# A change to a kernel

A Trainium2 kernel in raw Bass. Each change is traced through the code before it is run; then its result is given, and at the end why.

## The inputs

From the reference program:

~~~python
D_MODEL = 1024
BATCH = 1
SEQ = 256
DEPTH = 4
N_MIXERS = 3
N_A = (DEPTH + 2) // 3
N_B = (DEPTH + 1) // 3
N_C = DEPTH // 3
EPS = 1e-6
GM_CHUNK = 128
GM_GROUPS = 8
GM_INNER = 2 * D_MODEL
GM_GROUP_DIM = GM_INNER // GM_GROUPS
MLA_HEADS = 8
MLA_Q_RANK = D_MODEL // 4
MLA_KV_RANK = D_MODEL // 8
MLA_NOPE = 128
MLA_ROPE = 64
MLA_V = 128
ROPE_THETA = 10000.0
ATTN_BLOCK = 128
HG_HEADS = 8
HG_DK = 128
HG_DV = D_MODEL // HG_HEADS
HG_CHUNK = 64
FF_DIM = 2816
CONV_W = 3
DEPTH_2 = 2
D_MIX = D_MODEL
GROUP_DIM = 64
W_A = D_MIX // 4
W_SSD = D_MIX // 2
W_CONF = D_MIX - W_A - W_SSD
A_CONV = 3
SSD_HEAD_DIM = 64
SSD_HEADS = W_SSD // SSD_HEAD_DIM
SSD_GROUPS = 2
SSD_STATE = 128
SSD_CONV = 4
SSD_CHUNK = 128
SSD_XBC = W_SSD + 2 * SSD_GROUPS * SSD_STATE
CONF_KERNEL = 31
IN_COLS = 3 * W_A + W_SSD + SSD_XBC + SSD_HEADS + 2 * W_CONF
D_FF = ((8 * D_MODEL // 3 + 127) // 128) * 128
N_EXPERTS = 8
TOP_K = 2
D_FF_EXPERT = 7 * D_MODEL // 2
MOE_BLOCK = 128
EPS_2 = 1e-5
def setup_inputs(seed=0):
    out = dict(first_inputs(seed))
    for name, value in second_inputs(seed + 1).items():
        if name != "x":
            out[name + "_2"] = value
    return out
def setup_inputs(seed=0):
    import zlib
    import numpy as np
    out = dict(_drawn_inputs(seed))
    spreads = {}
    factors = {'conf_ln_g_2': 3.507,
     'conf_ln_b_2': 4.223,
     'norm_final_2': 8.125,
     'mla_q_norm_g': 3.006,
     'ssd_norm_w_2': 3.172,
     'norm_ffn_2': 2.934}
    for name, (base, spread) in spreads.items():
        noise = np.random.default_rng([zlib.crc32(name.encode()), seed]).standard_normal(out[name].shape)
        drawn = base * np.exp(spread * noise) if base else spread * noise
        out[name] = __import__('jax').numpy.asarray(drawn.astype(out[name].dtype))
    for name, factor in factors.items():
        out[name] = (out[name] * factor).astype(out[name].dtype)
    return out
~~~

## The kernel

This version passes the check below. Parts that the changes do not touch are left out, as marked.

~~~python
from contextlib import ExitStack
import concourse.bass as bass
from concourse import mybir
import numpy as np
F32 = mybir.dt.float32
I32 = mybir.dt.int32
ALU = mybir.AluOpType
ACT = mybir.ActivationFunctionType
AX_X = mybir.AxisListType.X
P = 128
TOK = 256
D = 1024
KD = D // P
DEPTH, DEPTH_2 = 4, 2
# ... lines 15 to 17 left out
GM_INNER, GM_GROUPS = 2048, 8
# ... lines 19 to 26 left out
EXPERTS, EF = 8, 3584
KE = EF // P
UNIT = 32
RANK_UNITS = [4, 3, 3, 3, 3, 3, 2]
RANKS = len(RANK_UNITS)
LOOP_UNITS = 2
MORE = [(0, 128), (0, 192), (1, 96), (1, 160), (1, 224), (2, 96), (2, 160), (3, 96), (4, 96), (6, 64)]
ENTRIES = EXPERTS + len(MORE)
UP_CHUNKS = [(4, 512), (4, 512), (4, 512), (2, 256)]
UP_SLOTS, DOWN_SLOTS = 14, 7
SLOTS = UP_SLOTS + DOWN_SLOTS
SLOT = 4096
LEVELS = [128, 64, 32, 16, 8, 4, 2, 1]
NEG = -1e30
RING = 4
SLAB_TILES = 16
ADA_TILES = 6 * D // P
# ... lines 44 to 49 stand in the diff
    "hg_in": (16, 16), "hg_o": (4, 16), "ff_up": (KF, 16), "ff_down": (16, KF // 2),
    "hy_in": (11, 16), "hy_out": (4, 16), "sw_up": (KF, 16), "sw_down": (16, KF // 2),
# ... lines 52 to 54 left out
    for kind, i in stages:
# ... lines 56 to 73 left out
def column_layout():
# ... lines 75 to 83 left out
    ]:
        at[name] = n
# ... lines 86 to 95 stand in the diff
        self.seen = {}
        self.made = 0
    def tick(self):
        self.made += 1
        return self.sem
    def own(self, eng):
        eng.wait_ge(self.sem, self.made)
    def wait(self, eng, n=1):
        self.seen[eng] = self.seen.get(eng, 0) + n
        eng.wait_ge(self.sem, self.seen[eng])
    def now(self, eng):
        return self.seen.get(eng, 0)
    def skip(self, eng, n):
        self.seen[eng] = self.seen.get(eng, 0) + n
def build(nc, ins, out, stages=STAGES):
# ... lines 111 to 115 left out
    with ExitStack() as ctx:
        def sb(name, shape, dt=F32):
            return ctx.enter_context(nc.sbuf_tensor(name, shape, dt))
        def sem(name):
            return ctx.enter_context(nc.semaphore(name))
        ring = sb("ring", [P, RING, SLAB_TILES * P])
        X = sb("X", [P, KD, TOK])
        H = sb("H", [P, KD, TOK])
        T = sb("T", [P, KD, TOK])
        C = sb("C", [P, 4, 2, TOK])
        A = sb("A", [P, 32, TOK])
        B = sb("B", [P, 64, TOK])
        R = sb("R", [P, TOK])
        S = sb("S", [P, 2, TOK])
        dg = sb("dg", [P, 2, P])
        U = sb("U", [P, KD, TOK + 4])
        dtw = sb("dtw", [P, KD * UNIT])
        posi = sb("posi", [P, TOK], I32)
        rt = sb("rt", [P, 6, 2, EXPERTS])
        vec = sb("vec", [P, NCOL])
        con = sb("con", [P, NCONST])
        mod = sb("mod", [P, DEPTH * 48])
        cact = sb("cact", [P, D])
        acol = sb("acol", [P, KD])
        gcol = sb("gcol", [P, KD])
        eps = sb("eps", [P, 2])
        wsbs = sb("wsbs", [P, 2 * GM_GROUPS * P])
        small = sb("small", [P, 64])
# ... lines 144 to 146 left out
        ps = [ctx.enter_context(nc.psum_tensor(f"ps{i}", [P, 512], F32)) for i in range(8)]
        ident = con[:, CONST["ident"]:CONST["ident"] + P]
        tri = con[:, CONST["tri"]:CONST["tri"] + P]
        negm = con[:, CONST["neg"]:CONST["neg"] + P]
        ones = con[:, CONST["ones"]:CONST["ones"] + P]
        fold = con[:, CONST["fold"]:CONST["fold"] + P]
        mean = con[:, CONST["mean"]:CONST["mean"] + P]
        ones_wide = con[:, CONST["ones"]:CONST["ones"] + TOK]
        def V(name, i=0, n=1):
            return vec[:, COL[name] + i:COL[name] + i + n]
        def sel(h):
            return con[:, CONST["sel"] + h * P:CONST["sel"] + (h + 1) * P]
# ... lines 159 to 169 stand in the diff
        slab_done = sem("slab_done")
        pe_done = Count(sem("pe_done"))
# ... lines 172 to 175 left out
        act_done = Count(sem("act_done"))
        act_pe = Count(sem("act_pe"))
        dve_act = Count(sem("dve_act"))
        dve_pe = Count(sem("dve_pe"))
        h_ready = Count(sem("h_ready"))
        sq_ready = Count(sem("sq_ready"))
        stat_done = Count(sem("stat_done"))
# ... lines 183 to 190 left out
        root_done = Count(sem("root_done"))
        diag_made = Count(sem("diag_made"))
        spread_done = Count(sem("spread_done"))
# ... lines 194 to 205 left out
        side_copied = sem("side_copied")
        side_added = sem("side_added")
        put_done = sem("put_done")
        y_done = sem("y_done")
        last_squared = sem("last_squared")
        eps_ready = sem("eps_ready")
        sv_free = Count(sem("sv_free"))
        att_free = sem("att_free")
        hg_squared = Count(sem("hg_squared"))
        hg_gated = Count(sem("hg_gated"))
# ... lines 216 to 218 left out
        def norm_of(kind, i):
            fresh = kind == "final_2" or (kind, i) == ("gmlp", 0)
            if kind == "final_2":
                return fresh, None, COL["norm_final_2"], None, None
            if kind in ("hybrid", "swiglu", "moe"):
                return fresh, None, COL["norm_mix_2" if kind == "hybrid" else "norm_ffn_2"] + i * KD, None, None
            m = i * 48 + (24 if kind == "ffn" else 0)
            return fresh, m, COL["ffn_g" if kind == "ffn" else "mix_g"] + i * KD, m + KD, m + 2 * KD
# ... lines 227 to 263 left out
        flat_c = C[:, :, :, :].rearrange("p a b t -> p (a b t)")
# ... lines 265 to 292 left out
        before, total = {}, dict(freed)
# ... lines 294 to 301 left out
        before["moe"] = total
# ... lines 303 to 315 stand in the diff
                src = ins["w_" + name]
                s = 0
                if name == "hy_in":
                    sp.wait_ge(slab_done, g0 - RING)
                    sp.dma_start(dtw[:, :], ins["w_dt"][use]).then_inc(dt_ready, 16)
# ... lines 321 to 331 stand in the diff
                        for b in range(RING):
                            g = g0 + s + b
                            sp.wait_ge(slab_done, i * RING + (g - RING + 1))
# ... lines 335 to 340 stand in the diff
                    sp.dma_start(ring[:, g % RING, 0:tiles * P], src[use * n + t])\
                      .then_inc(w_ready[g % RING], 16)
            def expert(r, e):
                for n in range(SLOTS):
# ... lines 345 to 348 left out
                    if not isinstance(need, int) or need > 0:
                        sp.wait_ge(moe_used, need)
                    src = ins["w_moe_up"][e * UP_SLOTS + n] if n < UP_SLOTS else \
                        ins["w_moe_down"][e * DOWN_SLOTS + (n - UP_SLOTS)]
                    sp.dma_start(slot_of[b], src).then_inc(moe_ready[b], 16)
            sp.wait_ge(slab_done, slabs_before_moe)
            sp.wait_ge(plan_ready, 1)
            for r in range(RANKS):
                expert(r, sp.value_load(plan_i[0:1, r:r + 1], min_val=0, max_val=EXPERTS - 1))
            sp.wait_ge(plan_ready, 2)
            end = sp.value_load(plan_i[0:1, ENTRIES:ENTRIES + 1], min_val=EXPERTS, max_val=ENTRIES)
            with sp.Fori(RANKS, end) as r:
                expert(r, sp.value_load(plan_i[0:1, bass.ds(r, 1)], min_val=0, max_val=EXPERTS - 1))
            h_ready.wait(sp, h_total - KD)
            for m in range(4):
                h_ready.wait(sp, 2)
                sp.dma_start(out[:, 2 * m:2 * m + 2, :], H[:, 2 * m:2 * m + 2, :]).then_inc(out_done, 16)
# ... lines 366 to 372 stand in the diff
                buf, ready, _ = ada_place(q)
                pool.dma_start(buf, ins["w_ada"][ADA_FIRST + q]).then_inc(ready, 16)
            for i in range(DEPTH - 1):
                pool.wait_ge(slab_done, first_slab[("ff_up", i)])
                for n in range(ADA_TILES):
                    q = ADA_LATE + i * ADA_TILES + n
                    if n >= ADA_DEEP:
                        pool.wait_ge(ada_used, ADA_FIRST + q - ADA_DEEP + 1)
                    buf, ready, _ = ada_place(q)
                    pool.dma_start(buf, ins["w_ada"][ADA_FIRST + q]).then_inc(ready, 16)
        @block.tensor
        def _(pe):
# ... lines 385 to 391 stand in the diff
            def bank_wait(sec, m, r=0):
                _, who = bank_uses(sec[0])
                pe.wait_ge({"act": free_act, "dve": free_dve}[who], r + (before[sec][who] + m - 3))
            def pair(bank, slot, src, n=TOK):
# ... lines 396 to 400 left out
            def pair_as_made(bank, slot):
                for j in range(2):
                    for k in range(KD):
                        if j == 0:
                            h_ready.wait(pe)
                        last = mm(bank[:, j * TOK:(j + 1) * TOK], ring[:, slot, k * 256 + j * P:k * 256 + j * P + P],
                                  H[:, k, :], start=(k == 0), stop=(k == KD - 1))
                return last
            def first_product(sec, shifted, sums):
                g0 = first_slab[sec]
                n = TOK + 1 if shifted else TOK
                slab_wait(g0)
# ... lines 413 to 470 left out
            def gemm_out(sec, src, tile_wait=None):
                g0 = first_slab[sec]
                for m in range(4):
# ... lines 474 to 478 left out
                    for j in range(2):
                        bank = ps[7][:, 0:TOK] if m == 3 and j else ps[m][:, j * TOK:(j + 1) * TOK]
                        for k in range(KD):
                            if tile_wait is not None and m == 0 and j == 0:
# ... lines 483 to 492 left out
            def token_sums(col, tiles, wait=lambda n: None, bank=6):
                for n, tile in enumerate(tiles):
                    wait(n)
                    for t in range(2):
                        last = mm(ps[bank][:, col + t:col + t + 1], tile[:, t * P:(t + 1) * P], mean[:, 0:1],
                                  start=n + t == 0, stop=n == len(tiles) - 1 and t == 1)
                return last
            def last_sums(m):
                for k in (2 * m, 2 * m + 1):
                    for t in range(2):
                        last = mm(ps[5][:, t:t + 1], U[:, k, t * P:(t + 1) * P], mean[:, 0:1],
                                  start=k + t == 0, stop=k == KD - 1 and t == 1)
                return last
            def spread_roots():
                diag_made.wait(pe)
                for t in range(2):
                    last = mm(ps[6][:, (2 + t) * P:(3 + t) * P], ones, dg[:, t, :], start=True, stop=True)
                last.then_inc(spread_done.sem, 1)
            def summed(bank=6):
                token_sums(0, [S[:, 0, :], T[:, 7, :]], lambda n: sq_ready.wait(pe), bank).then_inc(stat_done.sem, 1)
            def norm(kind, i):
                _, shift, _, _, _ = norm_of(kind, i)
                if kind == "moe":
                    return
# ... lines 517 to 528 stand in the diff
            def two_norms():
                def sums():
                    token_sums(0, [S[:, 0, :], T[:, 7, :]], lambda n: sq_ready.wait(pe))
                    sq_ready.wait(pe)
                    token_sums(2, [S[:, 1, :], T[:, 6, :]]).then_inc(stat_done.sem, 1)
                first_product(("hy_in", 0), False, sums)
            def gmlp(i):
# ... lines 536 to 545 stand in the diff
                        for k in range(KD):
# ... lines 547 to 553 stand in the diff
                for half in range(2):
                    last = mm(ps[4 + half][:, :], ones, wsbs[:, half * 512:half * 512 + 512], start=True, stop=True)
                last.then_inc(pe_done.sem, 1)
                for m in range(GM_GROUPS + 1, 2 * GM_GROUPS):
                    slab_wait(g0 + m)
                    bank_wait(sec, m)
                    pair(ps[m % 4], (g0 + m) % RING, H).then_inc(slab_done, 1)
# ... lines 561 to 576 left out
                gemm_deep(("gm_out", j), A, KG, 1, product_wait)
            def ffn(i):
# ... lines 579 to 584 left out
            def mla(i):
# ... lines 586 to 588 left out
                token_sums(2, [B[:, 2, :]]).then_inc(pe_done.sem, 1)
# ... lines 590 to 834 left out
            def moe(_):
# ... lines 836 to 884 left out
                def scatter(r, loop=False):
                    for m in range(4):
# ... lines 887 to 895 left out
                        last.then_inc(side_done, 1)
                        if loop and m:
                            pe.wait_ge(last_squared, r * 4 + m)
                            last_sums(m - 1)
                def expert(r, hg, loop):
                    nu = units(r)
                    n = 0
                    for c, (slots, width) in enumerate(UP_CHUNKS):
# ... lines 904 to 957 left out
                for r in range(RANKS):
                    if r:
                        pe.wait_ge(side_copied, r * 3 + 1)
                    expert(r, gathered[r % 2], False)
                pe.wait_ge(plan_ready, 2)
                end = pe.value_load(plan_i[0:1, ENTRIES:ENTRIES + 1], min_val=EXPERTS, max_val=ENTRIES)
                ends.append(end)
                with pe.Fori(RANKS, end) as r:
                    pe.wait_ge(side_copied, r * 3 + 2)
                    expert(r, gathered[RANKS % 2], True)
            pe.wait_ge(con_ready, 16)
            run({"norm": norm, "two_norms": two_norms, "ada": lambda _: None, "gmlp": gmlp, "ffn": ffn, "mla": mla, "hgrn": hgrn,
                 "hybrid": hybrid, "swiglu": swiglu, "moe": moe})
        @block.scalar
        def _(act):
            af = nc.scalar.activation
            def step(ins):
                ins.then_inc(act_step.tick(), 1)
                act_step.own(act)
            first = S[:, :, :].rearrange("p a t -> p (a t)")
            def evac(sec, func, dst):
# ... lines 979 to 998 left out
            def root(dst, src, n, e=0):
                return af(dst, src, ACT.Sqrt, bias=eps[:, e:e + 1], scale=1.0 / n)
            def tiles(buf, m0=0):
                return lambda m: buf[:, bass.ds(m * 2 + m0, 2), :].rearrange("p a t -> p (a t)")
            def norm(kind, i):
                _, shift, _, _, _ = norm_of(kind, i)
# ... lines 1005 to 1011 stand in the diff
                            .then_inc(h_ready.sem, 1)
            def two_norms():
                stat_done.skip(act, 1)
                dve_act.wait(act)
                af(small[:, 24:26], small[:, 24:26], ACT.Sqrt)
                af(small[:, 28:30], small[:, 26:28], ACT.Sqrt, bias=eps[:, 1:2]).then_inc(root_done.tick(), 1)
# ... lines 1018 to 1023 stand in the diff
                if i == 0:
# ... lines 1025 to 1035 left out
                def gelu_u(m):
                    act.wait_ge(slab_done, g0 + GM_GROUPS + m + 1)
# ... lines 1038 to 1040 left out
                dve_act.wait(act)
                root(small[:, 20:22], small[:, 18:20], GM_INNER).then_inc(act_done.tick(), 1)
                dve_act.wait(act)
# ... lines 1044 to 1049 left out
            def ffn(i):
# ... lines 1051 to 1053 left out
                def one(m, b, i4):
# ... lines 1055 to 1059 left out
                    src = first if isinstance(m, int) and m == 0 else ps[b % 4]
                    for half in range(2):
                        c = m * 8 + (COL["ff_conv"] + i * KF * 8 + half * 4)
                        ins = af(C[:, b % 4, half, :], src[:, half * TOK:(half + 1) * TOK], ACT.Identity,
                                 bias=vec[:, bass.ds(c + 3, 1)], scale=vec[:, bass.ds(c + 2, 1)])
# ... lines 1065 to 1212 left out
            def hybrid(i):
                sec, g0 = ("hy_in", i), first_slab[("hy_in", i)]
                d0 = before[sec]["dve"]
                def last_taps(t, k0):
                    act.wait_ge(slab_done, g0 + t + 1)
                    for j in range(2):
                        w = COL["conv_ssd"] + (i * 8 + k0 + j) * 5
                        ins = af(B[:, 4 + k0 + j, :], ps[t % 4][:, j * TOK:(j + 1) * TOK], ACT.Identity,
                                 bias=vec[:, w + 4:w + 5], scale=vec[:, w + 3:w + 4])
# ... lines 1222 to 1260 left out
                for k in range(2):
                    ins = af(B[:, 62 + k, :], A[:, 2 + k, :], ACT.Silu, bias=V("conf_ln_b", i * 2 + k),
                             scale=V("conf_ln_g", i * 2 + k))
                ins.then_inc(act_pe.tick(), 1)
            def moe(_):
                dve_act.wait(act)
                pe_done.skip(act, 1)
                for t in range(2):
                    pe_done.wait(act, 3 if t else 1)
                    for n in (2 * t, 2 * t + 1):
                        ins = af(B[:, 8 + 2 * n:10 + 2 * n, :].rearrange("p a t -> p (a t)"), ps[n][:, :], ACT.Identity,
                                 scale=small[:, 24 + t:25 + t])
                ins.then_inc(act_pe.tick(), 1)
                dve_act.wait(act)
                af(small[:, 40:42], small[:, 38:40], ACT.Exp).then_inc(act_done.tick(), 1)
# ... lines 1276 to 1284 left out
                def expert(r, loop):
# ... lines 1286 to 1302 left out
                    for g in range(4):
                        for u in range(nu):
                            ins = af(y_slot[u * UNIT:(u + 1) * UNIT, g * TOK:(g + 1) * TOK],
                                     ps[4 + u // 2][g * UNIT:(g + 1) * UNIT, (u % 2) * TOK:(u % 2 + 1) * TOK], ACT.Copy)
                        ins.then_inc(y_done, 1)
                copy_gathered(0, units(0), gathered[0])
                for r in range(RANKS):
                    expert(r, False)
                act.wait_ge(plan_ready, 2)
# ... lines 1312 to 1318 stand in the diff
        @block.vector
        def _(dve):
            tt, ts, stt = nc.vector.tensor_tensor, nc.vector.tensor_scalar, nc.vector.scalar_tensor_tensor
            def step(ins):
                ins.then_inc(dve_step.tick(), 1)
                dve_step.own(dve)
            def wide(ap, n):
                return ap.rearrange("p (o t) -> p o t", o=1).to_broadcast([P, n, TOK])
            def diagonals(dst, n, cols):
                each = cols.rearrange("p (n o) -> p n o", o=1).to_broadcast([P, n, P])
                return tt(dst, ident.rearrange("p (o c) -> p o c", o=1).to_broadcast([P, n, P]), each, ALU.mult)
            def square(k, n=2):
                xs = X[:, k:k + n, :]
                return tt(T[:, k:k + n, :], xs, xs, ALU.mult)
# ... lines 1333 to 1345 left out
            def u_tiles(nxt, k, n):
                for t in range(k, k + n):
                    if nxt[0] == "final_1":
                        col = V("norm_mix_2", t)
                    else:
                        _, shift, gain, _, _ = norm_of(*nxt)
# ... lines 1352 to 1354 left out
            def next_columns(nxt):
                _, shift, gain, scale, _ = norm_of(*nxt)
# ... lines 1357 to 1360 left out
            def residual(sec, per_bank, gated, nxt, between=lambda m: None, gain=None):
# ... lines 1362 to 1394 left out
                gather_squares(6, 1).then_inc(sq_ready.tick(), 1)
# ... lines 1396 to 1406 left out
                square(7, 1).then_inc(sq_ready.tick(), 1)
                if gain is not None:
                    step(times_gain(7, 1, gain))
                    tt(T[:, 6, :], X[:, 7, :], X[:, 7, :], ALU.mult).then_inc(sq_ready.tick(), 1)
# ... lines 1411 to 1423 left out
            def gate_columns(gate):
# ... lines 1425 to 1431 stand in the diff
                        stt(out=acol[:, :], in0=mod[:, scale:scale + KD], scalar=1.0, in1=vec[:, gain:gain + KD],
                            op0=ALU.add, op1=ALU.mult)
                    if gate < ADA_FIRST or gate >= ADA_TILES // 2:
                        gate_columns(gate)
                stat_done.skip(dve, 1)
                root_done.wait(dve)
                step(nc.vector.reciprocal(small[:, 24:26], small[:, 24:26]))
                diagonals(dg[:, :, :], 2, small[:, 24:26]).then_inc(diag_made.tick(), 1)
                spread_done.wait(dve)
                for k in range(KD):
# ... lines 1442 to 1448 left out
                    if shift is not None:
                        ins.then_inc(dve_act.tick(), 1)
                    else:
                        ins.then_inc(h_ready.sem, 1)
                if early(kind, i):
                    first_values(first_section(kind, i), shift is not None)
            def two_norms():
                stat_done.wait(dve)
# ... lines 1457 to 1459 left out
                tt(t, t, ps[6][:, 2:4], ALU.mult).then_inc(dve_act.tick(), 1)
                root_done.wait(dve)
# ... lines 1462 to 1464 left out
                diagonals(dg[:, :, :], 2, r).then_inc(diag_made.tick(), 1)
                spread_done.wait(dve)
                for k in range(KD):
                    tt(H[:, k, :], U[:, k, 0:TOK], ps[6][:, TOK:512], ALU.mult).then_inc(h_ready.sem, 1)
                first_values(("hy_in", 0), False)
            def ada_tile(w, n):
                return stt(out=w, in0=w, scalar=1.0, in1=cact[:, :], op0=ALU.mult, op1=ALU.mult,
                           accum_out=mod[:, n:n + 1])
            def ada_next(n):
                buf, ready, count = ada_place(n - ADA_FIRST)
                dve.wait_ge(ready, count)
                ada_tile(buf, n).then_inc(ada_used, 1)
            def ada_bias(lo, hi):
                dve.wait_ge(ada_used, hi)
# ... lines 1479 to 1501 stand in the diff
                step(ts(small[:, 16:18], small[:, 16:18], 1.0 / GM_INNER, None, ALU.mult))
# ... lines 1503 to 1510 left out
                ins.then_inc(dve_act.tick(), 1)
                pe_done.wait(dve)
                for g in range(GM_GROUPS):
                    for d in range(2):
                        ins = stt(out=sv_row[:, 2 * g + d, :], in0=ps[4 + g // 4][:, (g % 4) * P:(g % 4 + 1) * P],
                                  scalar=V("gm_ln_b", j * KG + 2 * g + d),
                                  in1=wsbs[:, (GM_GROUPS + g) * P:(GM_GROUPS + g + 1) * P], op0=ALU.mult, op1=ALU.add)
                step(ins)
# ... lines 1519 to 1525 stand in the diff
                        pe_done.wait(dve)
                        for d in range(2):
                            row = sv_row[:, 2 * g + d:2 * g + d + 1, :].to_broadcast([P, 2, P])
                            ins = stt(out=B[:, 16 + 2 * g + d, :].rearrange("p (c t) -> p c t", c=2),
                                      in0=ps[6 + g % 2][:, 2 * d * P:2 * (d + 1) * P].rearrange("p (c t) -> p c t", c=2),
                                      scalar=V("gm_ln_g", j * KG + 2 * g + d), in1=row, op0=ALU.mult, op1=ALU.add)
                        ins.then_inc(sv_free.tick(), 1)
                    sv_free.own(dve)
                    for m in range(2 * q, 2 * q + 2):
# ... lines 1535 to 1547 stand in the diff
                    src = S[:, :, :].rearrange("p a t -> p (a t)") if m == 0 else ps[m % 4]
                    dve.wait_ge(act_conv, i * KF + m + 1)
# ... lines 1550 to 1569 left out
                def between(m):
                    if i + 1 < DEPTH and m < 2:
                        for t in range(n + 40 + 4 * m, n + 44 + 4 * m):
                            ada_next(t)
                        if m == 1:
                            ada_bias(n, n + ADA_TILES)
# ... lines 1576 to 1888 left out
            def moe(_):
# ... lines 1890 to 1948 left out
                iota = con[:, CONST["iota"]:CONST["iota"] + P]
# ... lines 1950 to 1966 left out
                limit, live, nth = temp[:, 864:864 + nm], temp[:, 880:880 + nm], temp[:, 896:896 + nm]
# ... lines 1968 to 1972 left out
                base = con[:, CONST["base"]:CONST["base"] + nm]
# ... lines 1974 to 1990 left out
                def mult(r, c):
                    nu, half = units(r), UP_CHUNKS[c][1] // 2
                    def turn(u):
                        dve.wait_ge(h_made, units_before(r) * 4 + (c * nu + u + 1))
                        nc.vector.transpose(hidden_t(8 * c, u, half // UNIT), hidden[u][:, 0:half]).then_inc(h_turned, 1)
# ... lines 1996 to 2004 left out
                def add(r, loop=False):
                    dve.wait_ge(side_added, r * 4 + 1)
                    for m in range(4):
                        dve.wait_ge(side_done, r * 7 + (5 + m + 1))
                        xs = X[:, 2 * m:2 * m + 2, :].rearrange("p a t -> p (a t)")
                        tt(xs, xs, ps[7 - m % 2][:, :], ALU.add).then_inc(side_added, 1)
                        if loop:
                            dve.wait_ge(side_added, r * 4 + (m + 2))
                            tt(U[:, 2 * m:2 * m + 2, 0:TOK], X[:, 2 * m:2 * m + 2, :], X[:, 2 * m:2 * m + 2, :], ALU.mult)\
                                .then_inc(last_squared, 1)
                nc.vector.memset(small[:, 46:47], 0.0).then_inc(last_squared, 4 * RANKS)
                for r in range(RANKS):
                    if r:
                        add(r - 1)
                    mult(r, 0)
# ... lines 2020 to 2029 left out
                end = dve.value_load(plan_i[0:1, ENTRIES:ENTRIES + 1], min_val=EXPERTS, max_val=ENTRIES)
# ... lines 2031 to 2038 left out
                dve.wait_ge(side_added, end * 4 + 1)
            nc.vector.memset(eps[:, 0:1], EPS).then_inc(eps_ready, 1)
            nc.vector.memset(eps[:, 1:2], EPS_2).then_inc(eps_ready, 1)
            nc.vector.memset(small[:, 47:48], 0.0).then_inc(side_added, 1)
# ... lines 2043 to 2049 stand in the diff
    v = np.ascontiguousarray(v).reshape(-1, P)
    return v.T
# ... lines 2052 to 2057 left out
def deep(w, tiles):
    parts = w.shape[0] // P // tiles
    return w.reshape(parts, tiles, P, 8, P).transpose(3, 0, 2, 1, 4).reshape(8 * parts, P, tiles * P)
def lay_out(v):
# ... lines 2062 to 2120 left out
    vectors = {
# ... lines 2122 to 2136 left out
        "rope_sign": np.concatenate([-np.ones(half), np.ones(half), np.zeros(64)]).astype(np.float32).reshape(P, 1),
        "router": f["moe_router_2"][0].reshape(KD, P, EXPERTS).transpose(1, 0, 2).reshape(P, KD * EXPERTS),
    }
# ... lines 2140 to 2154 stand in the diff
    a["spatial"] = np.concatenate([ws, bs], 2).transpose(1, 0, 2)
    a["x"] = f["x"][0].reshape(TOK, KD, P).transpose(2, 1, 0)
    a["positions"] = np.broadcast_to(f["positions"][0], (P, TOK))
# ... lines 2158 to 2165 left out
    ins = {k: nc.dram_tensor(k, x.shape, _mybir.dt.from_np(x.dtype), kind="ExternalInput").ap()
           for k, x in arrays.items()}
# ... lines 2168 to 2172 left out
~~~

## The check

Each version is built for the chip and then run in the instruction-level simulator with its race detector on. The run must end, and the outputs must be finite and agree with the reference within bounds. A version can fail by a data race, a semaphore race, a deadlock, NaN or inf, wrong values, a read of memory that it has not written, or a refusal by the build. The simulator fills memory that was never written with NaN and refuses most reads of bytes that still belong to an earlier tile.

## Change 1, to the kernel above

~~~diff
--- before.py
+++ after.py
@@ -44,6 +44,7 @@
 ADA_FIRST = 16
 ADA_RING = 4
 ADA_DEEP = 16
+FIRST_PARTS = [(0, 2), (2, 4), (4, 6), (6, 7), (7, 8)]
 SLABS = {
     "gm_in": (2 * GM_INNER // 256, 16), "gm_out": (8, 16),
     "mla_a": (3, 16), "mla_qb": (3, 16), "mla_kvb": (1, 16), "mla_o": (4, 16),
@@ -86,10 +87,12 @@
         n += cols
     return at, n
 COL, NCOL = column_layout()
-CONST = {"mask": 0, "ident": 8 * P, "tri": 9 * P, "neg": 10 * P, "ones": 11 * P, "sel": 13 * P,
-         "iota": 21 * P, "prior": 22 * P, "expert": 22 * P + 8, "base": 22 * P + 16, "nth": 22 * P + 26,
-         "mean": 22 * P + 36, "fold": 23 * P + 36}
+CONST = {"ident": 0, "ones": P, "mean": 3 * P, "tri": 4 * P, "mask": 5 * P, "neg": 13 * P, "sel": 14 * P,
+         "iota": 22 * P, "prior": 23 * P, "expert": 23 * P + 8, "base": 23 * P + 16, "nth": 23 * P + 26,
+         "fold": 23 * P + 36}
 NCONST = 24 * P + 36
+CONST_FIRST = 5 * P
+VEC_FIRST = DEPTH * 48 + DEPTH * KD
 class Count:
     def __init__(self, sem):
         self.sem = sem
@@ -159,11 +162,14 @@
         w_ready = [sem(f"w_ready{b}") for b in range(RING)]
         vec_ready = sem("vec_ready")
         con_ready = sem("con_ready")
+        vec_rest = sem("vec_rest")
+        con_rest = sem("con_rest")
+        w_first = [sem(f"w_first{n}") for n in range(len(FIRST_PARTS))]
         in_ready = sem("in_ready")
         c_ready = sem("c_ready")
         spatial_ready = sem("spatial_ready")
         positions_ready = sem("positions_ready")
-        ada_first = [sem(f"ada_first{n}") for n in range(ADA_FIRST // 2)]
+        ada_first = [sem(f"ada_first{k}") for k in range(KD)]
         ada_ready = [sem(f"ada_ready{n}") for n in range(ADA_DEEP)]
         ada_used = sem("ada_used")
         out_done = sem("out_done")
@@ -303,13 +309,21 @@
         slabs_before_moe = n
         @block.sync
         def _(sp):
-            sp.dma_start(vec[:, :], ins["vectors"]).then_inc(vec_ready, 16)
             sp.dma_start(cact[:, :], ins["c_rows"]).then_inc(c_ready, 16)
             sp.dma_start(X[:, :, :], ins["x"]).then_inc(in_ready, 16)
-            sp.dma_start(con[:, :], ins["constants"]).then_inc(con_ready, 16)
-            for n in range(ADA_FIRST // 2):
-                sp.dma_start(B[:, 8 * n:8 * n + 8, :].rearrange("p (q a) t -> p q (a t)", q=2),
-                             ins["w_ada"][2 * n:2 * n + 2].rearrange("q p k -> p q k")).then_inc(ada_first[n], 16)
+            sp.dma_start(vec[:, 0:VEC_FIRST], ins["vectors"][:, 0:VEC_FIRST]).then_inc(vec_ready, 16)
+            sp.dma_start(con[:, 0:CONST_FIRST], ins["constants"][:, 0:CONST_FIRST]).then_inc(con_ready, 16)
+            first_pairs = ins["w_ada"][0:ADA_FIRST].rearrange("(q k) p c -> k p q c", q=2)
+            parts = 0
+            for k in range(KD):
+                sp.dma_start(B[:, 8 * k:8 * k + 8, :].rearrange("p (q a) t -> p q (a t)", q=2), first_pairs[k])\
+                  .then_inc(ada_first[k], 16)
+                lo, hi = FIRST_PARTS[parts]
+                if hi == k + 1:
+                    sp.dma_start(ring[:, :, lo * 256:hi * 256],
+                                 ins["w_gm_in"][0:RING, :, lo * 256:hi * 256].rearrange("s p c -> p s c"))\
+                      .then_inc(w_first[parts], 16)
+                    parts += 1
             for name, use in order:
                 n, tiles = SLABS[name]
                 g0 = first_slab[(name, use)]
@@ -321,11 +335,13 @@
                 if (name, use) == ("gm_in", 1):
                     sp.dma_start(wsbs[:, :], ins["spatial"][:, 1, :]).then_inc(spatial_ready, 16)
                 if g0 == 0:
-                    for b in range(RING):
-                        sp.dma_start(ring[:, b, 0:tiles * P], src[use * n + b]).then_inc(w_ready[b], 16)
+                    sp.dma_start(flat_c, src[RING]).then_inc(w_ready[0], 16)
+                    for b in range(1, RING):
+                        sp.wait_ge(slab_done, b + 1)
+                        sp.dma_start(ring[:, b, 0:tiles * P], src[RING + b]).then_inc(w_ready[b], 16)
                     sp.dma_start(wsbs[:, :], ins["spatial"][:, 0, :]).then_inc(spatial_ready, 16)
-                    sp.dma_start(posi[:, :], ins["positions"]).then_inc(positions_ready, 16)
-                    s = RING
+                    sp.dma_start(vec[:, VEC_FIRST:NCOL], ins["vectors"][:, VEC_FIRST:NCOL]).then_inc(vec_rest, 16)
+                    s = 2 * RING
                 rounds = (n - s) // RING
                 if rounds > 1:
                     with sp.Fori(0, rounds) as i:
@@ -335,6 +351,9 @@
                             sp.dma_start(ring[:, g % RING, 0:tiles * P],
                                          src[i * RING + (use * n + s + b)]).then_inc(w_ready[g % RING], 16)
                     s += rounds * RING
+                if g0 == 0:
+                    sp.dma_start(con[:, CONST_FIRST:NCONST], ins["constants"][:, CONST_FIRST:NCONST]).then_inc(con_rest, 16)
+                    sp.dma_start(posi[:, :], ins["positions"]).then_inc(positions_ready, 16)
                 for t in range(s, n):
                     g = g0 + t
                     sp.wait_ge(slab_done, g - RING + 1)
@@ -366,7 +385,7 @@
             sp.wait_ge(out_done, 64)
         @block.gpsimd
         def _(pool):
-            pool.wait_ge(ada_used, ADA_FIRST // 2)
+            pool.wait_ge(slab_done, RING)
             for q in range(ADA_LATE):
                 if q >= ADA_RING:
                     pool.wait_ge(ada_used, ADA_FIRST + q - ADA_RING + 1)
@@ -385,7 +404,7 @@
             mm = nc.tensor.matmul
             ends = []
             def slab_wait(g, r=0):
-                pe.wait_ge(w_ready[g % RING], r * 16 + 16 * (g // RING + 1))
+                pe.wait_ge(w_ready[g % RING], r * 16 + 16 * (g // RING))
             def banks_back(sec):
                 pe.wait_ge(free_act, before[sec]["act"])
                 pe.wait_ge(free_dve, before[sec]["dve"])
@@ -517,12 +536,12 @@
                 if early(kind, i):
                     first_product(first_section(kind, i), shift is not None, summed)
                     return
-                if kind == "final_2":
+                if (kind, i) == ("gmlp", 0):
+                    sq_ready.wait(pe)
+                    token_sums(0, [T[:, k, :] for k in range(2)]).then_inc(stat_done.sem, 1)
+                elif kind == "final_2":
                     pe.wait_ge(last_squared, ends[0] * 4)
                     last_sums(3).then_inc(stat_done.sem, 1)
-                elif norm_of(kind, i)[0]:
-                    token_sums(0, [T[:, k, :] for k in range(KD)], lambda n: sq_ready.wait(pe) if n % 2 == 0 else None)\
-                        .then_inc(stat_done.sem, 1)
                 else:
                     summed()
                 spread_roots()
@@ -536,10 +555,22 @@
                 j = i // 3
                 sec, g0 = ("gm_in", j), first_slab[("gm_in", j)]
                 if i == 0:
-                    slab_wait(g0)
                     banks_back(sec)
-                    pair_as_made(ps[0], g0 % RING).then_inc(slab_done, 1)
-                for m in range(1, GM_GROUPS + 1):
+                    for k in range(KD):
+                        for n, (lo, _) in enumerate(FIRST_PARTS):
+                            if k == lo:
+                                pe.wait_ge(w_first[n], 16)
+                        h_ready.wait(pe)
+                        for b in range(RING):
+                            w = ring[:, b, k * 256:(k + 1) * 256]
+                            for t in range(2):
+                                a, v = (H[:, k, t * P:(t + 1) * P], w) if b else (w[:, t * P:(t + 1) * P], H[:, k, :])
+                                last = mm(ps[b][:, t * TOK:(t + 1) * TOK], a, v, start=(k + t == 0),
+                                          stop=(k == KD - 1 and t == 1))
+                            if k == KD - 1:
+                                last.then_inc(slab_done, 1)
+                for m in range(1 if i else RING, GM_GROUPS + 1):
+                    slab = flat_c if (i, m) == (0, RING) else ring[:, (g0 + m) % RING, :]
                     slab_wait(g0 + m)
                     bank_wait(sec, m)
                     for t in range(2):
@@ -547,7 +578,7 @@
                             if i and m == 1 and t == 0:
                                 h_ready.wait(pe)
                             last = mm(ps[m % 4][:, t * TOK:(t + 1) * TOK], H[:, k, t * P:(t + 1) * P],
-                                      ring[:, (g0 + m) % RING, k * 256:(k + 1) * 256],
+                                      slab[:, k * 256:(k + 1) * 256],
                                       start=(k == 0), stop=(k == KD - 1))
                     last.then_inc(slab_done, 1)
                 dve_pe.wait(pe)
@@ -1005,7 +1036,17 @@
                 stat_done.wait(act)
                 af(small[:, 24:26], ps[5 if kind in ("moe", "final_2") else 6][:, 0:2], ACT.Sqrt, bias=eps[:, 0:1] if shift is not None else eps[:, 1:2])\
                     .then_inc(root_done.tick(), 1)
-                if shift is not None:
+                if (kind, i) == ("gmlp", 0):
+                    dve_act.wait(act)
+                    for k in range(KD):
+                        act.wait_ge(ada_used, 2 * k + 2)
+                        af(mod[:, k:k + 1], mod[:, k:k + 1], ACT.Identity, bias=V("ada_b", k))
+                        step(af(acol[:, k:k + 1], mod[:, KD + k:KD + k + 1], ACT.Identity, bias=gcol[:, k:k + 1],
+                                scale=V("mix_g", k)))
+                        dve_act.wait(act)
+                        af(H[:, k, :], T[:, k, :], ACT.Identity, bias=mod[:, k:k + 1], scale=acol[:, k:k + 1])\
+                            .then_inc(h_ready.sem, 1)
+                elif shift is not None:
                     for k in range(KD):
                         dve_act.wait(act)
                         af(H[:, k, :], T[:, k, :], ACT.Identity, bias=mod[:, shift + k:shift + k + 1])\
@@ -1018,6 +1059,9 @@
             def ada(_):
                 act.wait_ge(c_ready, 16)
                 af(cact[:, :], cact[:, :], ACT.Silu).then_inc(act_done.tick(), 1)
+                act.wait_ge(in_ready, 16)
+                af(T[:, 4:8, :], X[:, 4:8, :], ACT.Square).then_inc(act_done.tick(), 1)
+                act.wait_ge(vec_ready, 16)
             def gmlp(i):
                 j = i // 3
                 g0 = first_slab[("gm_in", j)]
@@ -1312,7 +1356,6 @@
                 end = act.value_load(plan_i[0:1, ENTRIES:ENTRIES + 1], min_val=EXPERTS, max_val=ENTRIES)
                 with act.Fori(RANKS, end) as r:
                     expert(r, True)
-            act.wait_ge(vec_ready, 16)
             act.wait_ge(eps_ready, 2)
             run({"norm": norm, "two_norms": two_norms, "ada": ada, "gmlp": gmlp, "ffn": ffn, "mla": mla, "hgrn": hgrn,
                  "hybrid": hybrid, "swiglu": swiglu, "moe": moe})
@@ -1425,7 +1468,7 @@
                 step(ts(gcol[:, :], mod[:, gate:gate + KD], 1.0, None, ALU.add))
             def norm(kind, i):
                 fresh, shift, gain, scale, gate = norm_of(kind, i)
-                if kind == "moe":
+                if kind == "moe" or (kind, i) == ("gmlp", 0):
                     return
                 if shift is not None:
                     if not early(kind, i):
@@ -1479,23 +1522,39 @@
                 step(tt(mod[:, lo:hi], mod[:, lo:hi], V("ada_b", lo, hi - lo), ALU.add))
             def ada(_):
                 dve.wait_ge(in_ready, 16)
-                for m in range(KD // 2):
-                    square(2 * m).then_inc(sq_ready.tick(), 1)
-                act_done.wait(dve)
-                for n in range(ADA_FIRST):
-                    dve.wait_ge(ada_first[n // 2], 16)
-                    ada_tile(B[:, 4 * n:4 * n + 4, :].rearrange("p a t -> p (a t)"), n).then_inc(ada_used, 1)
-                ada_bias(0, ADA_FIRST)
+                step(square(0, 4))
+                act_done.wait(dve, 2)
+                step(tt(T[:, 0:4, :], T[:, 0:4, :], T[:, 4:8, :], ALU.add))
+                tt(T[:, 0:2, :], T[:, 0:2, :], T[:, 2:4, :], ALU.add).then_inc(sq_ready.tick(), 1)
+                dve.wait_ge(vec_ready, 16)
+                stt(out=gcol[:, :], in0=V("ada_b", KD, KD), scalar=1.0, in1=V("mix_g", 0, KD), op0=ALU.add, op1=ALU.mult)\
+                    .then_inc(dve_act.tick(), 1)
+                for k in range(KD):
+                    dve.wait_ge(ada_first[k], 16)
+                    for q in range(2):
+                        ada_tile(B[:, 8 * k + 4 * q:8 * k + 4 * q + 4, :].rearrange("p a t -> p (a t)"), q * KD + k)\
+                            .then_inc(ada_used, 1)
+                    if k == 0:
+                        stat_done.skip(dve, 1)
+                        root_done.wait(dve)
+                        step(nc.vector.reciprocal(small[:, 24:26], small[:, 24:26]))
+                        diagonals(dg[:, :, :], 2, small[:, 24:26]).then_inc(diag_made.tick(), 1)
+                        spread_done.wait(dve)
+                    tt(T[:, k, :], X[:, k, :], ps[6][:, TOK:512], ALU.mult).then_inc(dve_act.tick(), 1)
             def gmlp(i):
                 j = i // 3
                 f0 = before[("gm_in", j)]["act"]
                 ws = wsbs[:, 0:GM_GROUPS * P].rearrange("p (g t) -> p g t", g=GM_GROUPS)
+                if i == 0:
+                    for n in range(ADA_FIRST, ADA_FIRST + 4):
+                        ada_next(n)
                 dve.wait_ge(spatial_ready, 16 * (j + 1))
                 tt(ws, ws, tri.rearrange("p (o t) -> p o t", o=1).to_broadcast([P, GM_GROUPS, P]), ALU.mult)\
                     .then_inc(dve_pe.tick(), 1)
                 if i == 0:
-                    for n in range(ADA_FIRST, ADA_TILES - 12):
+                    for n in range(ADA_FIRST + 4, ADA_FIRST + 8):
                         ada_next(n)
+                    dve.wait_ge(vec_rest, 16)
                 dve.wait_ge(free_act, f0 + GM_GROUPS + 1)
                 step(nc.vector.tensor_reduce(small[:, 16:18], small[:, 0:16].rearrange("p (t m) -> p t m", t=2),
                                              AX_X, ALU.add))
@@ -1519,7 +1578,9 @@
                 act_done.wait(dve)
                 nc.vector.reciprocal(small[:, 22:24], small[:, 20:22]).then_inc(dve_act.tick(), 1)
                 if i == 0:
-                    for n in range(ADA_TILES - 12, ADA_TILES - 4):
+                    ada_bias(ADA_FIRST, ADA_FIRST + 8)
+                    gate_columns(ADA_FIRST)
+                    for n in range(ADA_FIRST + 8, ADA_FIRST + 12):
                         ada_next(n)
                 for q in range(4):
                     for g in range(2 * q, 2 * q + 2):
@@ -1535,13 +1596,18 @@
                         dve.wait_ge(free_act, f0 + GM_GROUPS + m + 1)
                         tt(A[:, 2 * m:2 * m + 2, :], A[:, 2 * m:2 * m + 2, :], B[:, 16 + 2 * m:18 + 2 * m, :], ALU.mult)\
                             .then_inc(y_made.tick(), 1)
-                    if i == 0 and q < 2:
-                        ada_next(ADA_TILES - 4 + 2 * q)
-                        ada_next(ADA_TILES - 3 + 2 * q)
+                    if i == 0:
+                        ada_next(ADA_FIRST + 12 + 2 * q)
+                        ada_next(ADA_FIRST + 13 + 2 * q)
                 if i == 0:
-                    ada_bias(ADA_FIRST, ADA_TILES)
-                    gate_columns(ADA_FIRST)
-                residual(("gm_out", j), 2, True, ("ffn", i))
+                    dve.wait_ge(con_rest, 16)
+                def between(m):
+                    if i == 0 and m < 3:
+                        for n in range(ADA_FIRST + 20 + 4 * m, ADA_FIRST + 24 + 4 * m):
+                            ada_next(n)
+                        if m == 2:
+                            ada_bias(ADA_FIRST + 8, ADA_TILES)
+                residual(("gm_out", j), 2, True, ("ffn", i), between)
             def ffn(i):
                 sec = ("ff_up", i)
                 def one(m):
@@ -2043,7 +2109,6 @@
             for b in range(CREDIT):
                 nc.vector.memset(small[:, 48 + b:49 + b], 0.0).then_inc(free_act, 1)
                 nc.vector.memset(small[:, 56 + b:57 + b], 0.0).then_inc(free_dve, 1)
-            dve.wait_ge(vec_ready, 16)
             run({"norm": norm, "two_norms": two_norms, "ada": ada, "gmlp": gmlp, "ffn": ffn, "mla": mla, "hgrn": hgrn,
                  "hybrid": hybrid, "swiglu": swiglu, "moe": moe})
 def columns(v):
@@ -2140,15 +2205,16 @@
     assert [(n, COL[n]) for n in vectors] == list(COL.items())
     a["vectors"] = np.concatenate(list(vectors.values()), 1)
     s, t = np.arange(P)[:, None], np.arange(P)[None, :]
-    blocks = [(s // (2 * L) == t // (2 * L)) & (s // L % 2 == 0) & (t // L % 2 == 1) for L in LEVELS[1:]]
-    blocks += [s == t, s == t, s <= t, np.where(t <= s, 0.0, NEG), np.ones((P, TOK))]
+    blocks = [s == t, np.ones((P, TOK)), np.full((P, P), 1.0 / D), s <= t]
+    blocks += [(s // (2 * L) == t // (2 * L)) & (s // L % 2 == 0) & (t // L % 2 == 1) for L in LEVELS[1:]]
+    blocks += [s == t, np.where(t <= s, 0.0, NEG)]
     blocks += [np.broadcast_to(s == e, (P, P)) for e in range(8)]
     blocks += [np.broadcast_to(np.arange(P), (P, P))]
     blocks += [np.broadcast_to(EXPERTS - np.arange(EXPERTS), (P, EXPERTS))]
     blocks += [np.broadcast_to(np.arange(EXPERTS), (P, EXPERTS))]
     blocks += [np.broadcast_to(np.array([b for _, b in MORE]), (P, len(MORE)))]
     blocks += [np.broadcast_to(np.arange(1, len(MORE) + 1), (P, len(MORE)))]
-    blocks += [np.full((P, P), 1.0 / D), s % UNIT == t]
+    blocks += [s % UNIT == t]
     a["constants"] = np.concatenate([b.astype(np.float32) for b in blocks], 1)
     ws = f["gm_w_s"].transpose(0, 3, 1, 2).reshape(2, P, GM_GROUPS * P)
     bs = np.broadcast_to(f["gm_b_s"].reshape(2, 1, GM_GROUPS * P), (2, P, GM_GROUPS * P))
~~~

### Trace

1. The hunks in order.
 - `FIRST_PARTS` is added.
 - The constants are re-laid out, with `CONST_FIRST` and `VEC_FIRST`.
 - Semaphores `vec_rest`, `con_rest` and `w_first` are added; `ada_first` has eight entries.
 - SP: split loads of `vec` and `con`, ada pairs into B, slabs 0-3 in five parts, slab 4 into `flat_c`, slabs 5-7 into the ring.
 - Pool: its first wait becomes `slab_done >= 4`.
 - PE: `slab_wait` drops one round; the first norm sums two tiles; the first four slabs run k-major into ps[0..3].
 - ACT: squares T[4:8], then builds `mod`, `acol` and H itself.
 - DVE: a new `ada`; ada tiles 16-47 are spread over gmlp and its residual.
 - The general vec waits go, and the host blocks are reordered.

2. Constants. ident takes P, ones 2P, mean P, tri P, which gives 5P = `CONST_FIRST`. The seven level masks plus `s == t` reach 13P, neg 14P, sel 22P, iota 23P. Then 8+8+10+10 = 36 columns, and fold ends at 24P+36. Every offset matches.

3. First loads. At k=1,3,5,6,7 the `hi` values 2,4,6,7,8 match, so five parts go out and `parts` never overruns. `(q k)` with q=2 puts ada tile q*8+k at B[8k+4q:8k+4q+4], and DVE reads exactly that with `q * KD + k`. The last pair ends at B[64]. This closes.

4. Slab counts. Slab 4 brings `w_ready[0]` to 16, and `slab_wait(4)` asks 16*(4//4)=16. Slab 5 waits for `slab_done` 2 and brings `w_ready[1]` to 16. Slab 8 waits for 5 and gives 32, as asked. Slab 15 asks 48 on `w_ready[3]`: slabs 7, 11, 15. `s=8` leaves two `Fori` rounds. `flat_c` holds 4*2*256 = 2048 floats, one slab. Other users of `flat_c` during gmlp are left out.

5. Does interleaving t=0 and t=1 in one bank lose sums? `start=(k + t == 0)` clears the bank once. The Trainium skill's PSUM page says a matmul without `first_mm` overwrites where the bit is clear and adds where it is set. At k=0, t=1 the second half overwrites; from k=1 both add. Bank 0 takes weights as stationary (u) and banks 1-3 take H (v), as before. `banks_back` covers the four banks. The sums hold.

6. The norm. DVE squares T[0:4] with a step, and ACT squares T[4:8]. `act_done.wait(dve, 2)` covers Silu and Square. Folding to two tiles and multiplying by 1/D gives the same statistic. T[0] is overwritten only after `root_done`, which follows the PE sums. `dve_act` receives 1+8 increments and ACT waits 1+8. `sq_ready` has one of each. Does DVE use `ident` unloaded? `root_done` follows `stat_done`, which follows PE's `con_ready` wait.

7. Modulation. `gcol` = (ada_b+1)*mix_g; ACT forms mod*mix_g+gcol, the correct scale. `ada_used >= 2k+2` is met after both tiles of pair k. The bias write to `mod[:, k]` precedes the stepped `acol` write on the same FIFO engine. `VEC_FIRST` needs ada_b and mix_g to be the first vectors; that layout is left out, but 192+32 matches their sizes.

8. Late ada tiles. DVE takes 16-19, 20-23, 24-27, then 28-35 over q=0..3, then 36-39, 40-43, 44-47 in `between(0..2)`. All 32 are covered. `ada_bias(16,24)` precedes `gate_columns(16)`. The place where `residual` calls `next_columns` relative to `between(2)` is left out.

9. Pool start. `slab_done >= 4` follows H[7], which follows T[7] and tile 15, so all of B has been consumed by then. This is stronger than the old wait.

10. Pool's transition to the deep ring. The last late load, q=31, waits for `ada_used >= 16+31-4+1 = 44`, so tiles 44-47 may still be unread. Pool then waits for `slab_done >= first_slab[("ff_up", 0)]` = 16+8 = 24, and the first sixteen deep loads have no `ada_used` wait. Formerly all 48 tiles were consumed within `q < 2`, before the last `y_made`, so PE could not finish gm_out before that. Does any such order remain? Tiles 36-47 now lie in the residual, after every `y_made`. In the printed lines no wait ties PE's last gm_out slab to DVE's `between(2)`. Nothing printed orders the deep loads n=0..15 after the reads of tiles 44-47.

11. Do the buffers overlap? `ada_place` is left out. Sixteen deep buffers of 1024 floats take 64 tiles of 256, which is the whole of B, and no other printed tensor is that large. By size the four-slot ring could lie in B[0:16], which the old first Pool wait, `ada_used >= 8`, would free; its place is not printed. On that placement a deep DMA writes bytes that `ada_tile` reads and rewrites for 44-47 with nothing between them. Shared `ada_ready` entries would add mixed increments. This remains an inference from sizes.

12. Other split loads. `vec_rest` is waited on by DVE before its first use of gm_ln vectors, and `con_rest` before the residual. Use of `vec` by ACT in gmlp is left out. `spatial` follows `slab_done` 4, and DVE's wait for it comes after ada_next 16-19, which Pool starts at the same count; no cycle forms.

13. Weighing. Slab counts, bank flags, norm handshakes and constants all close. What stays open is the lost order between Pool's first deep loads and DVE's tiles 44-47, made probable as an overlap by the size of B. The race detector would be expected to report it as unordered access to SBUF; a disjoint `ada_place` would let the version pass. The forecast is a data race, held with moderate confidence.

Verdict before the run: it fails with a data race (chance of passing: 45 in 100).

### Result

The version failed with a semaphore race.

~~~text
SemaphoreRace: Pool (I-2530) increments semaphore 125:ada_ready0 from 128 to 144 and is not ordered after DVE (I-15935)'s wait for it >= 128, which can be met by Pool (I-2522) (incremented it to 128) and also by this update: on hardware the wait may pass after either.
~~~

## Trying a fix

Steps 10 and 11 found this: on `ada_ready0`, DVE's wait for 128 is tile 44's, and Pool's update from 128 to 144 is likely the first deep load. Pool needs `ada_used` at 48 before that load. This keeps the tiles spread over the residual.

~~~diff
--- before.py
+++ after.py
@@ -392,4 +392,5 @@
                 buf, ready, _ = ada_place(q)
                 pool.dma_start(buf, ins["w_ada"][ADA_FIRST + q]).then_inc(ready, 16)
+            pool.wait_ge(ada_used, ADA_TILES)
             for i in range(DEPTH - 1):
                 pool.wait_ge(slab_done, first_slab[("ff_up", i)])
~~~

`ada_used` reaches 48 only after DVE has passed its waits for tiles 44 to 47 and finished reading them, so both the increments and the buffer writes of the deep loads become ordered. No cycle forms, since those tiles need only late loads already issued. The remaining risk is a hidden second fault, such as `residual` reading modulation columns before `between(2)` adds their bias, or a left-out user of `flat_c`. Chance of passing: 82 in 100.

The patched version passed the check.

The run confirms that `pool.wait_ge(ada_used, ADA_TILES)` cures the fault; the patched version was not run on a chip. The two risks named in the forecast did not show. `ada_place`, which picks the entry, is left out, but the message's numbers fit the first deep load. I-2522 and I-2530 are eight apart: three waits and three loads for q=29 to 31, then the `slab_done` wait, then the first deep load. The try said that this load needs `ada_used` at 48. Entry 0 needs only 45, where tile 44's use is over, so the patch orders that load more strictly than it must.

## Why change 1 failed

The rule for a wait for at least a count decides the case: among DMA increments of 16 each, as here, an increment that the wait did not count is safe only when it is ordered after the wait, or after the increments that the wait counted. Before the change, tiles 44 to 47 were taken at q=0 and q=1, ahead of the `y_made` increments of q=2 and q=3 that gm_out needs, so `slab_done` 24 implied their use.

A chip is exposed too: the Trainium skill's DMA page says that with two DMAs in flight on one semaphore, the later one's engine increments can fill the earlier count. Nothing in the failing version makes load 28 land first, so tile 44 could be read stale.

The trace in hindsight. Step 10 found the missing order, and its numbers recount correctly: 44, 24, and tiles 36 to 47 in the residual. Step 11 then gave its weight to buffer overlap, which it admitted was an inference from the size of B, and gave the semaphore one clause: "Shared `ada_ready` entries would add mixed increments." Step 13 went on to forecast a data race, where the checker reported a semaphore race. It also said that a disjoint `ada_place` would let the version pass. That is false: with entry 0 shared, the semaphore race stands wherever the buffers lie.

The printed code pointed to the sharing more firmly than to the overlap. `ada_ready` has `ADA_DEEP`, that is 16, entries, and both Pool loops take `ready` from `ada_place(q)`. Sixteen deep slots with an entry each would use them all, the ring's four included. Step 11 never counted an entry across the two loops: the ring's eight loads on entry 0 give 8 * 16 = 128, and one more gives 144. The patched version bears out step 10, since one wait on `ada_used` was enough to pass.

To carry over. When consumption of ring-loaded tiles is moved later, recheck what holds the producer's next phase, and count each reused DMA semaphore across the phase boundary as well as checking the buffers for overlap.
